# A change to a kernel

A Trainium2 kernel in Tile. Each change is traced through the code before it is run; then its result is given, and at the end why.

## The inputs

From the reference program:

~~~python
D_MODEL = 1024
BATCH = 1
SEQ = 256
DEPTH = 2
GRID_W = 64
CTX_LEN = 256
RWKV_WIDTH = D_MODEL // 2
RWKV_HEAD = 64
RWKV_HEADS = RWKV_WIDTH // RWKV_HEAD
DECAY_LORA = 64
ICLR_LORA = 64
GATE_LORA = 128
CONV_WIDTH = D_MODEL - RWKV_WIDTH
CONV_K = 3
LNX_EPS = 64e-5
DIFF_HEADS = 4
DIFF_HEAD = 64
DIFF_VHEAD = 2 * DIFF_HEAD
DIFF_WIDTH = DIFF_HEADS * DIFF_VHEAD
NA_HEADS = 8
NA_HEAD = 64
NA_WIDTH = NA_HEADS * NA_HEAD
NA_MAX_ROWS = 8
NA_COLS = 16
ROPE_BASE = 10000.0
Q_BLOCK = 128
SUBLN_EPS = 1e-5
N_GROUPS = 4
EXPERTS_PER_GROUP = 4
N_EXPERTS = N_GROUPS * EXPERTS_PER_GROUP
TOP_K_IN_GROUP = 2
D_EXPERT = 512
RMS_EPS = 1e-6
N_EVEN = (DEPTH + 1) // 2
N_ODD = DEPTH // 2
EVEN_WIDTHS = (RWKV_WIDTH, RWKV_WIDTH, RWKV_WIDTH, DECAY_LORA, DECAY_LORA, ICLR_LORA, ICLR_LORA, GATE_LORA, CONV_WIDTH, CONV_WIDTH, CONV_WIDTH)
EVEN_PROJ = sum(EVEN_WIDTHS)
ODD_PROJ = sum(ODD_WIDTHS)
kernel_name = 'hybrid_rwkv7_shortconv_diffattn_natten_hmoe'
F32 = jnp.float32
~~~

The reference program's inputs, by name, type and shape:

~~~text
x: float32 [1, 256, 1024]
c: float32 [1, 1024]
ctx: float32 [1, 256, 1024]
c_ctx: float32 [1024]
ada_w: float32 [2, 1024, 6144]
ada_b: float32 [2, 6144]
norm_g: float32 [2, 2, 1024]
final_g: float32 [1024]
ev_w_in: float32 [1, 1024, 3456]
ev_w_out: float32 [1, 1024, 1024]
ev_decay_w0: float32 [1, 2, 512]
ev_decay_up: float32 [1, 2, 64, 512]
ev_iclr_a0: float32 [1, 2, 512]
ev_iclr_up: float32 [1, 2, 64, 512]
ev_gate_up: float32 [1, 128, 512]
ev_k_k: float32 [1, 512]
ev_k_a: float32 [1, 512]
ev_r_k: float32 [1, 8, 64]
ev_lnx_w: float32 [1, 512]
ev_lnx_b: float32 [1, 512]
ev_conv_w: float32 [1, 3, 512]
od_w_in: float32 [1, 1024, 3072]
od_w_out: float32 [1, 1024, 1024]
od_lambda: float32 [1, 4, 64]
od_subln: float32 [1, 128]
od_rel_bias: float32 [1, 8, 15, 31]
moe_wg: float32 [2, 1024, 4]
moe_bg: float32 [2, 4]
moe_we: float32 [2, 1024, 16]
moe_be: float32 [2, 16]
moe_w1: float32 [2, 16, 1024, 512]
moe_w3: float32 [2, 16, 1024, 512]
moe_w2: float32 [2, 16, 512, 1024]
~~~

## The kernel

This version passes the check below. Parts that the changes do not touch are left out, as marked.

~~~python
import itertools
import math
from contextlib import ExitStack, contextmanager
import numpy as np
import concourse.bass as bass
import concourse.tile as tile
from concourse import mybir
from concourse._compat import with_exitstack
F32 = mybir.dt.float32
F32R = mybir.dt.float32r
BF16 = mybir.dt.bfloat16
I32 = mybir.dt.int32
# ... lines 13 to 15 left out
PSUM = bass.MemoryType.PSUM
DRAM = bass.MemoryType.DRAM
P = 128
D = 1024
# ... lines 20 to 31 left out
def host_consts():
# ... lines 33 to 39 left out
    c[:, C_TRI:C_TRI + 128] = p[:, None] < j[None]
    c[:, C_ONE:C_ONE + 128] = 1.0
    c[:, C_IOTA:C_IOTA + 128] = j[None]
    m = np.arange(64)
    c[:, C_PI:C_PI + 128] = 8 * (p[:, None] % 2) + j[None] // 16 == j[None] % 16
    c[:, C_BM:C_BM + 64] = (p[:, None] % 64) // 16 == m[None] // 16
    c[:, C_SMALL:C_SMALL + 4] = [4, 3, 2, 1]
    c[:, C_SMALL + 4:C_SMALL + 20] = np.arange(16)
# ... lines 48 to 55 stand in the diff
    p = np.arange(P)
    inv = np.float32(10000.0) ** (-np.arange(16, dtype=np.float32) / np.float32(16))
    t = np.arange(L)
    pos = np.stack([t // 64, t % 64]).astype(np.float32)
    ang = pos[(p % 64) // 32] * inv[p % 16][:, None]
    c[:, 0:256] = np.cos(ang)
    c[:, 256:512] = np.where(((p % 32) < 16)[:, None], -np.sin(ang), np.sin(ang))
    c[p, 512 + (p ^ 16)] = 1.0
# ... lines 64 to 77 left out
def host_arrays(x):
    names = ["x", "ctx", "ada_w", "ada_b", "norm_g", "final_g", "ev_w_in", "ev_w_out", "ev_decay_up", "ev_iclr_up",
             "ev_gate_up", "od_w_in", "od_w_out", "od_lambda", "od_subln", "moe_w1", "moe_w3", "moe_w2"]
# ... lines 81 to 90 left out
def tile_kernel(ctx: ExitStack, tc: tile.TileContext, I, out, stage=99, dbg=None):
    nc = tc.nc
    dbg = dbg or {}
    mm, act = nc.tensor.matmul, nc.scalar.activation
    V, G = nc.vector, nc.gpsimd
# ... lines 96 to 98 left out
    cp = ctx.enter_context(tc.tile_pool(name="cp", bufs=1))
    ring0 = ctx.enter_context(tc.tile_pool(name="ring", bufs=NRING))
    slots = [(ring0, "w", NRING, None)] * NRING
    turn = [0]
    halves = {}
    def unit(shape):
# ... lines 105 to 108 left out
        if half == 0:
            halves[tag] = pool.tile([P, 2, D], F32, tag=tag, name="w", bufs=n)
# ... lines 111 to 114 left out
    def psum(**banks):
        es_ps.close()
        psums.clear()
        pp = es_ps.enter_context(tc.tile_pool(name="pp", bufs=1, space=PSUM))
        psums.update({t: (pp, n) for t, n in banks.items()})
    dr = ctx.enter_context(tc.tile_pool(name="dr", bufs=1, space=DRAM))
# ... lines 121 to 127 left out
    def ps(nm, tag="ps"):
        pp, n = psums.get(tag) or psums["ps"]
        return pp.tile([P, 512], F32, tag=tag if tag in psums else "ps", name=nm, bufs=n)
# ... lines 131 to 144 left out
    def split(src, hi, lo):
        for inst in (act(hi, src, AF.Copy), V.tensor_tensor(lo, src, hi.bitcast(F32), op=ALU.subtract)):
            if token[0]:
                inorder(inst, token[0])
# ... lines 149 to 162 left out
    def ada_steps(l, g):
# ... lines 164 to 170 left out
        for k in range(8):
            for h in range(2):
                w = unit([1024])
                c0 = g * 2048 + h * 1024
                nc.sync.dma_start(w, I["ada_w"][l, k * 128:(k + 1) * 128, c0:c0 + 1024])
# ... lines 176 to 178 left out
                if (k, h) != (7, 1):
                    yield
        sb = abt
        V.tensor_tensor(sb, acc, abt, op=ALU.add)
# ... lines 183 to 188 left out
        else:
            for i in range(2):
                nc.gpsimd.dma_start(bass.AP(tensor=adaD.tensor, offset=adaD.offset + (l * 2 + i) * 6144 + g * 2048,
                                            ap=[[512, 4], [1, 512]]), sb[i:128:32])
        yield
    def ada_group(l, g):
        for _ in ada_steps(l, g):
            pass
    def bcast(pool, tag, l, i, v, bufs=1, n=D, off=0, dst=None):
        t = pool.tile([P, n], F32, tag=tag, name=tag, bufs=bufs) if dst is None else dst
        nc.gpsimd.dma_start(t, bass.AP(tensor=adaD.tensor, offset=adaD.offset + (l * 2 + i) * 6144 + v * D + off,
                                       ap=[[0, P], [1, n]]))
        return t
    def token_tile(xs, t):
        return xs[t // 2][:, t % 2, :]
    def norm_T(l, xs, npool, hhi, hlo, tags):
        xn = [cp.tile([P, 2, D], F32, tag=tg, name="xn") for tg in ("x3", "x4")]
        st = npool.tile([P, 4], F32, tag="st", name="st")
        for t in range(4):
            act(token_tile(xn, t), token_tile(xs, t), AF.Square, accum_out=st[:, t:t + 1])
        V.tensor_scalar(st, st, 1.0 / D, 1e-6, op0=ALU.mult, op1=ALU.add)
        act(st, st, AF.Sqrt)
        V.reciprocal(st, st)
        for t in range(4):
            V.tensor_scalar(token_tile(xn, t), token_tile(xs, t), st[:, t:t + 1], None, op0=ALU.mult)
        mcol = npool.tile([P, 2, 8], F32, tag="mcol", name="mcol")
        sc = adaC[:, 2:4, :, :].rearrange("p j m i -> p i (j m)")
        sh = adaC[:, 0:2, :, :].rearrange("p j m i -> p i (j m)")
        gcol = cols[:, PC["ng"] + l * 16:PC["ng"] + l * 16 + 8]
        for i in range(2):
            V.scalar_tensor_tensor(mcol[:, i, :], sc[:, i, :], 1.0, gcol, op0=ALU.add, op1=ALU.mult)
        for k in range(8):
            tp = ps("nT")
            for t in range(4):
                nc.tensor.transpose(tp[:, t * 128:(t + 1) * 128], token_tile(xn, t)[:, k * 128:(k + 1) * 128], ident)
            hf = npool.tile([P, 512], F32, tag=tags[k % 2], name="hf")
            for i in range(2):
                s = slice(256, 512) if i == 0 else slice(0, 256)
# ... lines 227 to 240 stand in the diff
            G.tensor_tensor(sc[i], sc[i], ngb, op=ALU.mult)
            G.tensor_tensor(sc[i], sc[i], ngb, op=ALU.add)
        for t in (2, 3, 0, 1):
            i, c = 1 if t < 2 else 0, slice(t * 128, t * 128 + 128)
            n, s = token_tile(xn, t), st[:, t, 0:1]
# ... lines 246 to 252 stand in the diff
            V.reciprocal(s, s)
            for g in range(2):
                hs = slice(g * 512, g * 512 + 512)
                V.scalar_tensor_tensor(n[:, hs], n[:, hs], s, sh[i][:, hs], op0=ALU.mult, op1=ALU.add)
                tp = ps("nT")
# ... lines 258 to 280 stand in the diff
            order = [(k, a) for k in range(8) for a in range(len(tiles))]
            for k, a in order if h == 0 else sorted(order, key=lambda o: (o[1], o[0])):
                c = slice(a * 128, a * 128 + 128)
                whi, wlo = ws[k]
                mm(accs[a], ohi[:, k, c], whi, start=(k == 0), stop=False)
                mm(accs[a], ohi[:, k, c], wlo, start=False, stop=False)
                mm(accs[a], olo[:, k, c], whi, start=False, stop=(k == 7))
                if k == 7:
                    t = tiles[a]
                    tt = pool.tile([P, 512], F32, tag="wt", name="wt", bufs=2)
                    V.tensor_tensor(tt, accs[a], g1[1 if t < 2 else 0], op=ALU.mult)
                    (G if h == 0 and a % 2 else V).tensor_tensor(token_tile(x1, t)[:, hs], tt, token_tile(x1, t)[:, hs],
                                                                 op=ALU.add)
                    done(a, h)
# ... lines 295 to 297 left out
    def moe(l, tiles, cap, ng, x1, pm, pn, hhi, hlo):
        NT, Z = len(tiles), 14 * cap
        nconds = 2 if l == 0 else 1
        yD = dr.tile([Z + P, D], F32, name="yD") if l == 0 else None
        hD = dr.tile([NT * P, D], F32, name=f"hD{l}")
# ... lines 303 to 311 left out
        nc.gpsimd.dma_start(rt, I["rt"][l])
        wge = rt[:, 0:160].rearrange("p (k n) -> p k n", k=8)
        lg = pm.tile([P, NT, 20], F32, name="lg")
        st = pm.tile([P, NT, 2], F32, name="st2")
        ngb = pn.tile([P, D], F32, tag="hT", name="ngb")
        nc.gpsimd.dma_start(ngb, bass.AP(tensor=I["norm_g"].tensor,
                                         offset=I["norm_g"].offset + (2 * l + 1) * D, ap=[[0, P], [1, D]]))
        sc2 = [bcast(pn, f"sc2{i}", l, i, 4) for i in range(nconds)]
        sh2 = [bcast(pn, f"sh2{i}", l, i, 3) for i in range(nconds)]
        for i in range(nconds):
            V.scalar_tensor_tensor(sc2[i], sc2[i], 1.0, ngb, op0=ALU.add, op1=ALU.mult)
        hold = {}
        def token_norm(a, h):
            t = tiles[a]
            i = 1 if t < 2 else 0
            hs_ = slice(h * 512, h * 512 + 512)
            if h == 0 and a % 2 == 0:
                hold[a // 2] = cp.tile([P, 2, D], F32, tag=("x4", "x3")[a // 2], name="hfs")
            hf, s = hold[a // 2][:, a % 2, :], st[:, a, 0:1]
            act(hf[:, hs_], token_tile(x1, t)[:, hs_], AF.Square, accum_out=st[:, a, h:h + 1])
            V.tensor_tensor(hf[:, hs_], token_tile(x1, t)[:, hs_], sc2[i][:, hs_], op=ALU.mult)
            if h == 0:
                return
            V.tensor_tensor(s, s, st[:, a, 1:2], op=ALU.add)
            V.tensor_scalar(s, s, 1.0 / D, 1e-6, op0=ALU.mult, op1=ALU.add)
# ... lines 337 to 340 left out
            for g in range(2):
                hs_ = slice(g * 512, g * 512 + 512)
# ... lines 343 to 346 left out
            acc2 = ps("rl", "rl")
            hT2 = pn.tile([P, D], F32, tag="hT", name="hT")
            for g in range(2):
                acc = ps("rT", "rT")
# ... lines 351 to 360 left out
        def route():
# ... lines 362 to 411 left out
            def rest():
                g_, s_ = T_([NT, 4], "g_"), T_([NT], "s_")
# ... lines 414 to 426 left out
                for j, f in enumerate((f1, f2)):
                    t16 = T_([NT, 16], f"t16{j}")
                    if l == 0:
# ... lines 430 to 434 left out
                        V.tensor_scalar(ra, ra, float(cap), None, op0=ALU.is_lt)
# ... lines 436 to 446 left out
                V.tensor_scalar(over, rk0, float(cap), None, op0=ALU.is_ge)
                V.tensor_tensor(over, over, comb, op=ALU.mult)
                V.tensor_scalar(cm, cm, float(cap), 16.0, op0=ALU.is_gt, op1=ALU.mult)
                V.tensor_copy(nexp, cm)
            return rest
        def experts(pe, ysb, rest, spare=None):
            N = ng * cap
            NG = 16 // ng
            groups = {}
            def lists(g):
                Pg = pe.tile([P, NT, N] if l == 0 else [P, NT, ng, 2, cap], F32R, tag="Pg", name="Pg")
                iota = cst[:, C_IOTA:C_IOTA + cap]
                for a in range(NT):
                    if l == 1:
                        V.tensor_tensor(Pg[:, a], iota[:, None, None, :].to_broadcast([P, ng, 2, cap]),
                                        rk[:, a, g * ng:(g + 1) * ng, None, None].to_broadcast([P, ng, 2, cap]),
                                        op=ALU.is_equal)
                    elif g == 0 or a % 2:
                        V.tensor_tensor(Pg[:, a].rearrange("p (e c) -> p e c", e=ng),
                                        iota[:, None, :].to_broadcast([P, ng, cap]),
                                        rk[:, a, g * ng:(g + 1) * ng, None].to_broadcast([P, ng, cap]), op=ALU.is_equal)
                    else:
                        for e in range(ng):
                            G.tensor_scalar(Pg[:, a, e * cap:(e + 1) * cap], iota, rk[:, a, g * ng + e:g * ng + e + 1],
                                            None, op0=ALU.is_equal)
                XT = [pe.tile([P, 8, N], dt, tag=f"XT{i}", name="XT", bufs=2)
                      for i, dt in enumerate((F32R, F32R) if l == 0 else (F32,))]
                groups[g] = (Pg, XT)
            def gather(g, k):
# ... lines 476 to 481 left out
                if l == 0:
                    split(acc[:, 0:N], XT[0][:, k], XT[1][:, k])
                else:
                    act(XT[0][:, k], acc[:, 0:N], AF.Copy)
            def start0(e, es_, XT):
                hs = []
                for m in ("moe_w1", "moe_w3"):
                    acc = ps("h", "h")
# ... lines 490 to 497 stand in the diff
                            mm(acc[0:cap, :], XT[0][:, k, es_], whi[:, kk_], start=(k == 0), stop=False)
                            mm(acc[0:cap, :], XT[0][:, k, es_], wlo[:, kk_], start=False, stop=False)
                            mm(acc[0:cap, :], XT[1][:, k, es_], whi[:, kk_], start=False, stop=(k == 7))
                        if hh < 3 or m == "moe_w1":
                            yield
                gg = pe.tile([P, 512], F32, tag="gg", name="gg", bufs=l + 1)
                act(gg[0:cap], hs[0], AF.Silu)
                V.tensor_tensor(gg[0:cap], gg[0:cap], hs[1], op=ALU.mult)
                yield gg
            def finish0(e, gg):
                acc = ps("gT", "gT")
                for f in range(4):
                    nc.tensor.transpose(acc[:, f * cap:(f + 1) * cap], gg[0:cap, f * 128:(f + 1) * 128],
                                        ident[0:cap, 0:cap])
                gT = [pe.tile([P, 4, cap], F32R, tag=f"gT{i}", name="gT", bufs=2) for i in range(2)]
                split(acc[:, 0:4 * cap].rearrange("p (f c) -> p f c", f=4), *gT)
                y = [ps("y0", "y"), ps("y1", "y")]
# ... lines 515 to 528 stand in the diff
                for hh in range(4):
                    ws = [wload(I[m][l, e, hh * 256:(hh + 1) * 256, :], 2, 512) for m in ("moe_w1", "moe_w3")]
                    for kk_ in range(2):
                        k = hh * 2 + kk_
                        for j in range(2):
                            mm(acc[64 * j:64 * j + 64, :], XT[0][:, k, es_], ws[j][:, kk_, :],
                               start=(k == 0), stop=(k == 7))
                    if hh < 3:
                        yield
# ... lines 538 to 540 left out
                yield gg
            def finish1(e, gg):
                acc = ps("gT", "gT")
                for f in range(4):
                    nc.tensor.transpose(acc[:, f * cap:(f + 1) * cap], gg[64:128, f * 128:(f + 1) * 128],
                                        ident[64:128, 64:128])
                gT = pe.tile([P, 4, cap], F32, tag="gT", name="gT", bufs=2)
                act(gT, acc[:, 0:4 * cap].rearrange("p (f c) -> p f c", f=4), AF.Copy)
                y = ps("y0", "y")
                for f in range(4):
                    w = unit([1024])
                    nc.sync.dma_start(w, I["moe_w2"][l, e, f * 128:(f + 1) * 128, :])
                    for h in range(2):
                        mm(y[64 * h:64 * h + 64, :], gT[:, f, :], w[:, h * 512:(h + 1) * 512],
# ... lines 555 to 557 left out
            def beyond(room):
# ... lines 559 to 564 left out
                with tc.For_i(0, n, 1) as e:
                    V.tensor_copy(oc[:, :, None], over[:, :, bass.ds(e, 1)])
                    for a, t in enumerate(tiles):
                        nc.sync.dma_start(hb, hD[a * P:(a + 1) * P, :])
                        for k in range(8):
                            acc = ps("fT", "gT")
# ... lines 571 to 573 left out
                        for f in range(4):
                            for j, m in enumerate(("moe_w1", "moe_w3")):
                                nc.sync.dma_start(wb, I[m][l, bass.ds(e, 1), :, f * 128:(f + 1) * 128]
# ... lines 577 to 584 left out
                            acc = ps("fT", "gT")
                            nc.tensor.transpose(acc[:, 0:128], gb, ident)
                            V.tensor_copy(gTb, acc[:, 0:128])
                            nc.sync.dma_start(w2b, I["moe_w2"][l, bass.ds(e, 1), f * 128:(f + 1) * 128, :]
# ... lines 589 to 591 left out
                        for h in range(2):
                            hs_ = slice(h * 512, (h + 1) * 512)
                            V.scalar_tensor_tensor(hb[:, hs_], y[h], oc[:, a:a + 1], g2[t][:, hs_],
                                                   op0=ALU.mult, op1=ALU.mult)
                            V.tensor_tensor(token_tile(x1, t)[:, hs_], hb[:, hs_], token_tile(x1, t)[:, hs_], op=ALU.add)
            def begin(e):
                g, j = divmod(e, ng)
                return start(e, slice(j * cap, (j + 1) * cap), groups[g][1])
# ... lines 600 to 607 left out
            def add_y(t, hs_, y, tt, eng=V):
                V.tensor_tensor(tt, y, g2[t][:, hs_], op=ALU.mult)
                eng.tensor_tensor(token_tile(x1, t)[:, hs_], tt, token_tile(x1, t)[:, hs_], op=ALU.add)
            def all0():
                zt = ysb[:, 1, :]
                G.memset(zt, 0.0)
                nc.gpsimd.dma_start(yD[Z:Z + P, :], zt)
                rooms = []
                order = [(2, 2), (3, 3), (0, 0), (1, 1)]
                r = slice(0, cap)
                steps = begin(0)
                for e in range(16):
                    g, j = divmod(e, ng)
                    if j == 0 and g + 1 < NG:
                        lists(g + 1)
                    if e == 15:
# ... lines 624 to 630 stand in the diff
                                G.tensor_tensor(token_tile(x1, t), y0, token_tile(x1, t), op=ALU.add)
                    else:
                        for gg in steps:
                            pass
                        token[0] = "last" if e == 14 else None
                        steps = begin(e + 1)
                        next(steps)
                        token[0] = None
                    if e == 13:
# ... lines 640 to 642 left out
                        for i in range(2):
                            acc = ps("PT", "gT")
                            for a in range(NT):
                                one = groups[NG - 1][0][:, a, N - (2 - i) * cap:N - (1 - i) * cap].bitcast(F32)
# ... lines 647 to 653 left out
                    if e < 14:
# ... lines 655 to 657 left out
                        nc.gpsimd.dma_start(yD[e * cap:(e + 1) * cap, :], o[r, :])
                    else:
                        for h in range(2):
                            weighted(y[h], sw[r, e - 14:e - 13], yhi(e - 14, h)[r], ylo(e - 14, h)[r])
                    gather_next(e)
                    if e == 12:
                        for t in [cp.tile([P, 2, D], F32, tag="x3", name="room")] + [
                                pe.tile([P, N * 8 // D, D], F32, tag=f"XT{i}", name="room", bufs=2) for i in range(2)]:
# ... lines 666 to 675 stand in the diff
                    for h in range(2):
                        acc = ps("sc", "h")
                        for i in range(2):
                            mm(acc, PT[r, i, a], yhi(i, h)[r], start=(i == 0), stop=False)
                            mm(acc, PT[r, i, a], ylo(i, h)[r], start=False, stop=(i == 1))
                        hs_ = slice(h * 512, h * 512 + 512)
                        add_y(t, hs_, acc, ysb[:, a % 2, hs_])
            def all1():
                accs = [[ps("ac", "acc") for _ in range(2)] for _ in range(2)]
                def places(g):
                    PT = pe.tile([P, ng, NT, 128], F32R, tag="PT", name="PT", bufs=2)
                    sw = pe.tile([P, ng], F32, tag="sw", name="sw", bufs=2)
                    for j in range(ng):
                        acc = ps("PT", "gT")
                        ones_ = [groups[g][0][:, a, j].rearrange("p i c -> p (i c)").bitcast(F32) for a in range(NT)]
                        for a, one in enumerate(ones_):
                            nc.tensor.transpose(acc[:, a * 128:(a + 1) * 128], one, ident)
                        for a, one in enumerate(ones_):
# ... lines 694 to 699 left out
                for e in range(16):
# ... lines 701 to 707 left out
                    if e < 15:
                        steps = begin(e + 1)
                        next(steps)
# ... lines 711 to 713 left out
                    for a in range(2):
                        for h in range(2):
                            r = slice(64 * h, 64 * h + 64)
# ... lines 717 to 721 left out
                    if e == 12:
                        rooms = []
                        for t in (cp.tile([P, 2, D], F32, tag="x3", name="room"),
                                  pe.tile([P, 2, D], F32, tag="XT0", name="room", bufs=2)):
                            rooms += [t[:, i, :] for i in range(2)]
                        beyond(rooms)
                warm(AF.Sqrt, yhi)
                for a, t in enumerate(tiles):
                    for h in range(2):
                        add_y(t, slice(h * 512, h * 512 + 512), accs[a][h],
# ... lines 732 to 736 left out
            g2t = cp.tile([P, 2, D], F32, tag="x4", name="g2t")
# ... lines 738 to 742 left out
    psum(ps=3, pj=2, lv=2, ad=1)
    ada_group(0, 0)
    es_rw = ctx.enter_context(ExitStack())
    pP = es_rw.enter_context(tc.tile_pool(name="pP", bufs=1))
    rT, kT, vT, kkn = (pP.tile([P, 4, 512], F32, tag=t, name=t) for t in ("rT", "kT", "vT", "kkn"))
# ... lines 748 to 779 left out
    def features(step):
# ... lines 781 to 786 left out
        AR = AR4[step % 4]
# ... lines 788 to 791 left out
        G.tensor_tensor(sw, Lp, sw, op=ALU.subtract)
# ... lines 793 to 808 left out
        for hp in range(2):
# ... lines 810 to 813 left out
    def gram(step):
        AR, BK = st_[step]["AR"], st_[step]["BK"]
        AT = (cp.tile([P, 2, 8, 128], F32, tag="x3", name="AT") if step % 3 == 2 else
              cp.tile([P, 2, 8, 128], F32, tag="x", name="AT", bufs=2))
# ... lines 818 to 831 left out
        for hp in range(2):
# ... lines 833 to 838 left out
    def inverse(step):
        AT = st_[step]["AT"]
        NK, Q = NK2[step % 2], Q3[step % 3]
        xs = dr.tile([8, P, 16], F32, tag="xs", name="xs", bufs=2)
        for hp in range(2):
# ... lines 844 to 847 left out
        for hp in range(2):
# ... lines 849 to 852 left out
        nc.sync.dma_start(X, bass.AP(tensor=xs.tensor, offset=xs.offset, ap=[[256, 64], [0, 2], [1, 256]]))
# ... lines 854 to 868 left out
        nc.sync.dma_start(bass.AP(tensor=xt.tensor, offset=xt.offset + 16384, ap=[[128, 128], [1, 128]]), TT)
# ... lines 870 to 884 left out
        for n, hp, rs in both:
# ... lines 886 to 889 left out
        for n, hp, rs in both:
# ... lines 891 to 894 left out
        for n, hp, rs in both:
            mm(acc[rs, n * 64:(n + 1) * 64], Y[:, n], Q[:, n, hp], start=True, stop=True)
        for hp in range(2):
# ... lines 898 to 900 left out
        for n, hp, rs in both:
# ... lines 902 to 907 left out
        for n, hp, rs in both:
            mm(acc[lo32[hp], n * 32:(n + 1) * 32], Y2[hi32[hp], n], Q[hi32[hp], n, hp, 32:64], start=True, stop=True)
        for hp, r0 in enumerate(lo32):
            act(Q[r0, :, hp, 32:64], v8(acc[r0, 0:256]), AF.Copy)
        st_[step]["Q"] = Q
    def values(step):
        AT = st_[step]["AT"]
        UV = pR2[0].tile([P, 8, 2, 64], F32, tag="UV", name="UV", bufs=2)
        for hp in range(2):
# ... lines 917 to 940 left out
    def chain(step):
# ... lines 942 to 951 left out
        for n, hp, rs, cs in both:
# ... lines 953 to 956 left out
        if step < 7:
# ... lines 958 to 960 left out
            S = pR2[0].tile([P, 512], F32, tag="S", name="S", bufs=2)
            src = acc
            if step > 0:
                V.tensor_tensor(S, acc, S0, op=ALU.add)
                src = S
# ... lines 966 to 969 left out
        for n, hp, rs, cs in both:
# ... lines 971 to 980 left out
    with ExitStack() as es:
        pA = es.enter_context(tc.tile_pool(name="pA", bufs=1))
        hh = [pA.tile([P, 4, 512], F32R, name=f"hh{i}") for i in range(3)]
        hh.append(pP.tile([P, 4, 512], F32R, tag="y", name="hh3"))
# ... lines 985 to 990 left out
        def proj(c0, n, evac):
# ... lines 992 to 994 left out
            for i in range(n):
                acc = ps("pj", "pj")
                for h in range(2):
                    whi = pA.tile([P, 4, 128], F32R, tag="whi", name="whi", bufs=3)
                    wlo = pA.tile([P, 4, 128], F32R, tag="wlo", name="wlo", bufs=3)
# ... lines 1000 to 1021 left out
        act(kkn, kkn, AF.Exp, scale=-0.5)
# ... lines 1023 to 1026 left out
        AR4.append(cp.tile([P, 8, 2, 128], F32, tag="x4", name="AR"))
# ... lines 1028 to 1057 left out
        for _ in ahead:
# ... lines 1059 to 1063 left out
    psum(ps=2, pc=2, y=1, lv=1, vt=1, ad=1)
    pR2.append(es_r2.enter_context(tc.tile_pool(name="pR2", bufs=1)))
    yT = pP.tile([P, 4, 512], F32, tag="y", name="yT")
    ahead = itertools.chain(ada_steps(1, 1), ada_steps(1, 2))
    Q3.append(pR2[0].tile([P, 8, 2, 64], F32, name="Q2"))
# ... lines 1069 to 1072 left out
    AR4.append(pR2[0].tile([P, 8, 2, 128], F32, name="AR3"))
# ... lines 1074 to 1093 left out
    def readout(half):
        hs = slice(half * 256, half * 256 + 256)
        v2 = lambda a: a.rearrange("p (q t) -> p q t", q=2)
        ts = []
        for g in range(2):
            qs = slice(2 * g, 2 * g + 2)
            acc = ps("mu")
            for q in range(2):
                mm(acc[:, q * 256:(q + 1) * 256], BO, yT[:, 2 * g + q, hs], start=True, stop=True)
            V.scalar_tensor_tensor(yT[:, qs, hs], v2(acc), -1.0 / 64, yT[:, qs, hs], op0=ALU.mult, op1=ALU.add)
            t1 = pR1.tile([P, 512], F32, tag=("Lp", "E2")[g], name="t1")
            act(v2(t1), yT[:, qs, hs], AF.Square)
# ... lines 1106 to 1108 left out
            ts.append((qs, t1, acc))
# ... lines 1110 to 1113 left out
        for qs, t1, acc in ts:
            y = yT[:, qs, hs]
            G.tensor_tensor(v2(t1), v2(t1), rT[:, qs, hs], op=ALU.mult)
            V.tensor_tensor(y, y, v2(t1), op=ALU.mult)
            V.tensor_tensor(y, y, kT[:, qs, hs], op=ALU.add)
    for step in range(8):
# ... lines 1120 to 1130 left out
        for _ in range(5):
            next(ahead, None)
# ... lines 1133 to 1137 left out
    lmb = cp.tile([P, 4, 64], F32, name="lmb")
    nc.scalar.dma_start(lmb, bass.AP(tensor=I["od_lambda"].tensor, offset=I["od_lambda"].offset,
                                     ap=[[0, P], [1, 256]]))
    lam = cp.tile([P, 2], F32, name="lam")
# ... lines 1142 to 1146 left out
    V.tensor_scalar(lam[:, 0:1], lam[:, 0:1], -LI, None, op0=ALU.add)
    slb = cp.tile([P, P], F32, name="slb")
    nc.scalar.dma_start(slb, bass.AP(tensor=I["od_subln"].tensor, offset=I["od_subln"].offset, ap=[[0, P], [1, P]]))
    V.tensor_scalar(slb, slb, 1.0 - LI, None, op0=ALU.mult)
    skew = dr.tile([8, 7, 64, 127], F32, name="skew")
    for h in range(8):
        nc.gpsimd.dma_start(skew[h], bass.AP(tensor=I["relb"].tensor, offset=I["relb"].offset + (h * 15 + 4) * 127,
                                             ap=[[127, 7], [0, 64], [1, 127]]))
# ... lines 1155 to 1160 stand in the diff
        x1 = [cp.tile([P, 2, D], F32, tag="x", name="x1", bufs=2) for _ in range(2)]
        for i, nm in enumerate(("ctx", "x")):
            nc.gpsimd.dma_start(x1[i], I[nm][0].rearrange("(t p) d -> p t d", p=P))
        ohi = pO.tile([P, 8, 512], F32R, name="ohi")
        olo = pO.tile([P, 8, 512], F32R, name="olo")
        for j in range(4):
            cv = pO.tile([P, 512], F32, tag="cv", name="cv", bufs=1)
            nc.scalar.dma_start(cv, cvD[:, j, :])
            split(cv, ohi[:, 4 + j, :], olo[:, 4 + j, :])
            split(yT[:, j, :], ohi[:, j, :], olo[:, j, :])
# ... lines 1171 to 1177 stand in the diff
            nc.sync.dma_start(dbg["x1"][:, 2 * i:2 * i + 2, :], x1[i])
    if stage <= 3:
        return
    psum(ps=1, h=3, ga=1, gT=1, y=2)
    with tc.tile_pool(name="pe0", bufs=1) as pe:
        ysb = pP.tile([P, 2, D], F32, tag="y", name="ysb")
        with more_ring(*[(pe, "w", 3, None)] * 3):
            def spare():
                a, b, c = (pP.tile([P, 4, 512], F32R, tag=t, name="spare") for t in ("vT", "kkn", "rT"))
# ... lines 1187 to 1196 stand in the diff
            nc.sync.dma_start(dbg["x2"][:, 2 * i:2 * i + 2, :], x1[i])
    if stage <= 4:
        return
    Wd = I["od_w_in"][0]
    es_m = ctx.enter_context(ExitStack())
    pm = es_m.enter_context(tc.tile_pool(name="pm1", bufs=1))
    mhi = pm.tile([P, 2, D], F32R, name="mhi")
    pX = es_m.enter_context(tc.tile_pool(name="pX", bufs=1))
    def xtile(shape, dt=F32):
        return pX.tile([P] + shape, dt, tag="w", name="xw", bufs=NX)
    es_n = ctx.enter_context(ExitStack())
    pB = es_n.enter_context(tc.tile_pool(name="pB", bufs=1))
    nqT = pB.tile([P, 4, 256], F32, name="nqT")
    nkT = pB.tile([P, 4, 512], F32, name="nkT")
    nv = pB.tile([P, 4, 512], F32, name="nv")
    ohi = pB.tile([P, 8, 256], F32R, name="ohi1")
    olo = pB.tile([P, 8, 256], F32R, name="olo1")
    def transpose4(src, dst):
        acc = ps("t4", "t4")
        for k in range(4):
            nc.tensor.transpose(acc[:, k * 128:(k + 1) * 128], src[:, k * 128:(k + 1) * 128], ident)
        act(dst, acc.rearrange("p (k q) -> p k q", k=4), AF.Copy)
    with ExitStack() as es:
        pA = es.enter_context(tc.tile_pool(name="pA1", bufs=1))
# ... lines 1221 to 1244 stand in the diff
                acc = ps("pj", "pj")
                for k in range(8):
                    mm(acc[:, 0:n], whi[:, k, :], khi[k][:, 512 - n:], start=(k == 0), stop=False)
                    mm(acc[:, 0:n], whi[:, k, :], klo[k][:, 512 - n:], start=False, stop=False)
                    mm(acc[:, 0:n], wlo[:, k, :], khi[k][:, 512 - n:], start=False, stop=(k == 7))
                evac(i, acc)
        def proj_tok(c0, dst):
# ... lines 1252 to 1259 stand in the diff
                    for t in range(4):
                        c = slice(t * 128, t * 128 + 128)
                        mm(accs[t], khi[k][:, c], whi[:, kk_], start=(k == 0), stop=False)
                        mm(accs[t], khi[k][:, c], wlo[:, kk_], start=False, stop=False)
                        mm(accs[t], klo[k][:, c], whi[:, kk_], start=False, stop=(k == 7))
            for t in range(4):
                act(dst(t), accs[t], AF.Copy)
# ... lines 1267 to 1273 stand in the diff
        def ev_dq(i, acc):
            act(dqT[:, i, :], acc[:, 0:256], AF.Copy)
            rope(dqT[:, i, :])
        def ev_dk(i, acc):
# ... lines 1278 to 1283 stand in the diff
        for qt in range(2):
            qs = slice(qt * 128, qt * 128 + 128)
            ob = pA.tile([P, 512], F32, tag="ob", name="ob", bufs=2)
            for h in range(4):
                es_ = []
                sm = pA.tile([P, 4], F32, tag="sm", name="sm", bufs=4)
                for m in range(2):
                    rs = slice(64 * m, 64 * m + 64)
# ... lines 1292 to 1295 left out
                    e_ = pA.tile([P, 512], F32, tag=f"e{m}", name=f"e{m}", bufs=2)
                    act(e_, acc, AF.Exp, scale=0.125, bias=sm[:, m:m + 1], accum_out=sm[:, 2 + m:3 + m])
                    es_.append(e_)
# ... lines 1299 to 1302 left out
                wT = pA.tile([P, 4, 128], F32, tag="wT", name="wT", bufs=2)
                transpose4(es_[0], wT)
                oacc = ps("do", "t4")
                for k in range(4):
                    mm(oacc[:, 0:128], wT[:, k, :], dv[:, k, h * 128:(h + 1) * 128],
                       start=(k == 0), stop=(k == 3))
                act(ob[:, h * 128:(h + 1) * 128], oacc[:, 0:128], AF.Copy)
            ss = pA.tile([P, 4], F32, tag="ss", name="ss", bufs=2)
            sq = pA.tile([P, 512], F32, tag="wT", name="sq", bufs=2)
            for h in range(4):
                act(sq[:, h * 128:(h + 1) * 128], ob[:, h * 128:(h + 1) * 128], AF.Square, accum_out=ss[:, h:h + 1])
            V.tensor_scalar(ss, ss, 1.0 / 128, 1e-5, op0=ALU.mult, op1=ALU.add)
            act(ss, ss, AF.Sqrt)
            V.reciprocal(ss, ss)
# ... lines 1317 to 1330 stand in the diff
            pTs = []
# ... lines 1332 to 1342 stand in the diff
                    sm = pT.tile([P, 2], F32, tag="sn", name="sn", bufs=4)
                    V.tensor_reduce(sm[:, 0:1], s_, axis=AX, op=ALU.max)
                    V.tensor_scalar(sm[:, 0:1], sm[:, 0:1], -1.0, None, op0=ALU.mult)
# ... lines 1346 to 1360 stand in the diff
            split(nT, ohi[:, 4 + q, :], olo[:, 4 + q, :])
        psum(ps=1, wo=2, rT=2, rl=1)
# ... lines 1363 to 1372 stand in the diff
    if stage <= 5:
        return
    psum(ps=1, acc=4, h=2, y=1)
    with tc.tile_pool(name="pe1", bufs=1) as pe:
        fg = cp.tile([P, 2, D], F32, tag="x", name="fg", bufs=2)[:, 0, :]
        nc.scalar.dma_start(fg, bass.AP(tensor=I["final_g"].tensor, offset=I["final_g"].offset, ap=[[0, P], [1, D]]))
        with more_ring(*[(pe, "w", NE1, None)] * NE1):
# ... lines 1380 to 1382 left out
    es_rw.close()
    st = cp.tile([P, 2, 2], F32, name="stf")
    sq = cp.tile([P, 2, D], F32, tag="x3", name="sq")
    for t in range(2):
        xt_, s = x1[1][:, t, :], st[:, t, 0:1]
        for h in range(2):
            hs = slice(h * 512, h * 512 + 512)
            act(sq[:, t, hs], xt_[:, hs], AF.Square, accum_out=st[:, t, h:h + 1])
            (V if h else G).tensor_tensor(xt_[:, hs], xt_[:, hs], fg[:, hs], op=ALU.mult)
        V.tensor_tensor(s, s, st[:, t, 1:2], op=ALU.add)
        V.tensor_scalar(s, s, 1.0 / D, 1e-6, op0=ALU.mult, op1=ALU.add)
        act(s, s, AF.Sqrt)
        V.reciprocal(s, s)
        for h in range(2):
            hs = slice(h * 512, h * 512 + 512)
            if h:
                act(xt_[:, hs], xt_[:, hs], AF.Copy, scale=s)
            else:
                V.tensor_scalar(xt_[:, hs], xt_[:, hs], s, None, op0=ALU.mult)
            (nc.sync if h else nc.scalar).dma_start(out[t * P:(t + 1) * P, hs], xt_[:, hs])
def kernel(**inputs):
# ... lines 1404 to 1406 left out
    arrays, I = {}, {}
    for name, a in host_arrays({k: np.asarray(v) for k, v in inputs.items()}).items():
        arrays[f"in_{name}_dram"] = a
        I[name] = nc.dram_tensor(f"in_{name}_dram", a.shape, mybir.dt.from_np(a.dtype), kind="ExternalInput").ap()
    o = nc.dram_tensor("out_0_dram", (1, L, D), F32, kind="ExternalOutput").ap()
    with tile.TileContext(nc) as tc:
        tile_kernel(tc, I, o[0])
    return _run(nc, [arrays], core_ids=[0]).results[0]["out_0_dram"]
~~~

## The check

Each version is built for the chip and then run in the instruction-level simulator with its race detector on. The run must end, and the outputs must be finite and agree with the reference within bounds. A version can fail by a data race, a semaphore race, a deadlock, NaN or inf, wrong values, a read of memory that it has not written, or a refusal by the build. The simulator fills memory that was never written with NaN and refuses most reads of bytes that still belong to an earlier tile. Tile gives a tile its slot at its first write; tiles of one tag take their slots in the order in which the code first writes them, while other ready work may be reordered; a deadlock over slots is found when the kernel is built.

## Change 1, to the kernel above

~~~diff
--- before.py
+++ after.py
@@ -48,8 +48,7 @@
     return c
 NRING = 5
 NX = 3
-NW1 = 6
-NE1 = 9
+NE1 = 3
 NC1 = 704
 def host_consts1():
     c = np.zeros((P, NC1), np.float32)
@@ -227,14 +226,13 @@
                 act(hf[:, s], tp[:, s], AF.Identity, scale=mcol[:, i, k:k + 1], bias=sh[:, i, k:k + 1])
             split(hf, hhi[k], hlo[k])
         return xn
-    def norm_T1(x, npool, khi, klo):
-        st = npool.tile([P, 4, 2], F32, name="st")
-        xn = [cp.tile([P, 2, D], F32, tag=tg, name="xn") for tg in ("x3", "x4")]
-        ngb = xn[0][:, 1, :]
+    def norm_T1(x, pool, khi, klo):
+        st = pool.tile([P, 4, 2], F32, name="st")
+        xn = [cp.tile([P, 2, D], F32, tag=tg, name="xn") for tg in ("x4", "x3")]
+        ngb = xn[1][:, 1, :]
         nc.scalar.dma_start(ngb, bass.AP(tensor=I["norm_g"].tensor, offset=I["norm_g"].offset + 2 * D,
                                          ap=[[0, P], [1, D]]))
-        sc, sh = [[t[:, i, :] for i in range(2)] for t in (npool.tile([P, 2, D], F32, tag=tg, name=tg, bufs=2)
-                                                           for tg in ("XT0", "XT1"))]
+        sc, sh = [[pW.tile([P, D], F32, tag=tg, name=tg, bufs=3) for i in range(2)] for tg in ("whi", "wlo")]
         for i in range(2):
             bcast(None, None, 1, i, 1, dst=sc[i])
             bcast(None, None, 1, i, 0, dst=sh[i])
@@ -246,7 +244,7 @@
             for h in range(2):
                 hs = slice(h * 512, h * 512 + 512)
                 act(n[:, hs], token_tile(x, t)[:, hs], AF.Square, accum_out=st[:, t, h:h + 1])
-                G.tensor_tensor(n[:, hs], token_tile(x, t)[:, hs], sc[i][:, hs], op=ALU.mult)
+                (V if h else G).tensor_tensor(n[:, hs], token_tile(x, t)[:, hs], sc[i][:, hs], op=ALU.mult)
             V.tensor_tensor(s, s, st[:, t, 1:2], op=ALU.add)
             V.tensor_scalar(s, s, 1.0 / D, 1e-6, op0=ALU.mult, op1=ALU.add)
             act(s, s, AF.Sqrt)
@@ -258,23 +256,21 @@
                 for k in range(4):
                     nc.tensor.transpose(tp[:, k * 128:(k + 1) * 128], n[:, (4 * g + k) * 128:(4 * g + k + 1) * 128], ident)
                 split(tp.rearrange("p (k t) -> p k t", k=4), khi[g][:, :, c], klo[g][:, :, c])
-        return xn
-    def out_proj(l, Wo, tiles, pool, ohi, olo, x1, done, late=None):
+            if t == 3:
+                yield xn
+        yield
+    def split_tiles():
+        return (pW.tile([P, 2, 512], F32R, tag=t, name=t, bufs=3) for t in ("whi", "wlo"))
+    def out_proj(l, Wo, tiles, pool, ohi, olo, x1, done, late):
         for h in range(2):
             hs = slice(h * 512, h * 512 + 512)
             g1 = [bcast(pool, f"g1{i}", l, i, 2, n=512, off=h * 512) for i in range(2 if l == 0 else 1)]
             ws = []
             for kh in range(4):
                 w = wload(Wo[kh * 256:(kh + 1) * 256, hs], 2, 512)
-                for kk_ in range(2):
-                    k = 2 * kh + kk_
-                    if late and h and k > 3:
-                        whi, wlo = late(k)
-                    else:
-                        whi, wlo = (pool.tile([P, 512], F32R, tag=t, name=t, bufs=NW1 if late else 8)
-                                    for t in ("whi", "wlo"))
-                    split(w[:, kk_, :], whi, wlo)
-                    ws.append((whi, wlo))
+                whi, wlo = late if (h, kh) == (1, 3) else split_tiles()
+                split(w, whi, wlo)
+                ws += [(whi[:, i], wlo[:, i]) for i in range(2)]
             if h:
                 warm(AF.Sqrt, ws[-1][0])
             accs = [ps("wo", "wo") for _ in tiles]
@@ -490,8 +486,7 @@
                     hs.append(acc[0:cap, :])
                     for hh in range(4):
                         w = wload(I[m][l, e, hh * 256:(hh + 1) * 256, :], 2, 512)
-                        whi = pe.tile([P, 2, 512], F32R, tag="whi", name="whi", bufs=3)
-                        wlo = pe.tile([P, 2, 512], F32R, tag="wlo", name="wlo", bufs=3)
+                        whi, wlo = split_tiles()
                         split(w, whi, wlo)
                         for kk_ in range(2):
                             k = hh * 2 + kk_
@@ -515,14 +510,12 @@
                 for f in range(4):
                     w = unit([1024])
                     nc.sync.dma_start(w, I["moe_w2"][l, e, f * 128:(f + 1) * 128, :])
-                    whi = pe.tile([P, 1024], F32R, tag="whi", name="w2hi", bufs=3)
-                    wlo = pe.tile([P, 1024], F32R, tag="wlo", name="w2lo", bufs=3)
-                    split(w, whi, wlo)
+                    whi, wlo = split_tiles()
+                    split(w.rearrange("p (h c) -> p h c", h=2), whi, wlo)
                     for h in range(2):
-                        hs_ = slice(h * 512, (h + 1) * 512)
-                        mm(y[h][0:cap, :], gT[0][:, f, :], whi[:, hs_], start=(f == 0), stop=False)
-                        mm(y[h][0:cap, :], gT[0][:, f, :], wlo[:, hs_], start=False, stop=False)
-                        mm(y[h][0:cap, :], gT[1][:, f, :], whi[:, hs_], start=False, stop=(f == 3))
+                        mm(y[h][0:cap, :], gT[0][:, f, :], whi[:, h], start=(f == 0), stop=False)
+                        mm(y[h][0:cap, :], gT[0][:, f, :], wlo[:, h], start=False, stop=False)
+                        mm(y[h][0:cap, :], gT[1][:, f, :], whi[:, h], start=False, stop=(f == 3))
                 return [y[h][0:cap, :] for h in range(2)]
             def start1(e, es_, XT):
                 acc = ps("h", "h")
@@ -624,7 +617,7 @@
                         for n, gg in enumerate(steps):
                             if n > 2:
                                 a, t = order[n - 3]
-                                y0, y1 = rooms[2 * a:2 * a + 2]
+                                y0, y1 = rooms[2 * (n - 3):2 * (n - 3) + 2]
                                 inorder(act(y0, y0, AF.Copy, scale=wk[:, 0, a:a + 1]))
                                 inorder(V.scalar_tensor_tensor(y0, y1, wk[:, 1, a:a + 1], y0, op0=ALU.mult, op1=ALU.add))
                                 inorder(V.tensor_tensor(y0, y0, g2[t], op=ALU.mult))
@@ -666,10 +659,10 @@
                             rooms += [t[:, i, :] for i in range(t.shape[1])]
                         beyond(rooms)
                     if e == 13:
-                        for a, t in order:
+                        for n, (a, t) in enumerate(order):
                             for j in range(2):
                                 nc.gpsimd.indirect_dma_start(
-                                    out=rooms[2 * a + j], out_offset=None, in_=yD,
+                                    out=rooms[2 * n + j], out_offset=None, in_=yD,
                                     in_offset=bass.IndirectOffsetOnAxis(ap=idx[:, j, a:a + 1], axis=0))
                 warm(AF.Sqrt, yhi(1, 1)[r])
                 for a, t in order:
@@ -1155,6 +1148,7 @@
     es_r2.close()
     es_r1.close()
     psum(ps=1, wo=4, rT=2, rl=1)
+    pW = es_rw.enter_context(tc.tile_pool(name="pW", bufs=1))
     es_m = ctx.enter_context(ExitStack())
     pm = es_m.enter_context(tc.tile_pool(name="pm0", bufs=1))
     with tc.tile_pool(name="pO", bufs=1) as pO:
@@ -1171,7 +1165,8 @@
         hh = [pP.tile([P, 2, D], F32R, tag=t, name="hh") for t in ("vT", "kkn", "rT", "kT")]
         hhi, hlo = ([hh[2 * i + a // 2][:, a % 2, :] for a in range(4)] for i in range(2))
         token_norm, route, experts = moe(0, [0, 1, 2, 3], 96, 4, x1, pm, pO, hhi, hlo)
-        out_proj(0, I["ev_w_out"][0], [0, 1, 2, 3], pO, ohi, olo, x1, token_norm)
+        out_proj(0, I["ev_w_out"][0], [0, 1, 2, 3], pO, ohi, olo, x1, token_norm,
+                 [pO.tile([P, 2, 512], F32R, name=f"late{i}") for i in range(2)])
         rest = route()
     if "x1" in dbg:
         for i in range(2):
@@ -1187,10 +1182,6 @@
                 return (lambda i, h: a[:, 2 * i + h]), (lambda i, h: b[:, 2 * i + h]), \
                     c[:, 0:2, :].rearrange("p i (a t) -> p i a t", a=4)
             experts(pe, ysb, rest, spare)
-        psum(ps=2, pj=4, t4=2)
-        kt = [[pP.tile([P, 4, 512], F32R, tag=t, name=t) for t in tags] for tags in (("rT", "kT"), ("vT", "kkn"))]
-        khi, klo = ([t[k // 4][:, k % 4, :] for k in range(8)] for t in kt)
-        xn = norm_T1(x1, pe, *kt)
     es_m.close()
     if "x2" in dbg:
         for i in range(2):
@@ -1221,24 +1212,18 @@
         dqT = xtile([4, 256])
         dkT = [xtile([2, 512]) for _ in range(2)]
         dv = pP.tile([P, 4, 512], F32, tag="y", name="dv")
-        Bm = [t.rearrange("p a (h r c) -> p (a h) r c", r=4, c=64) for t in xn]
+        kt = [[pP.tile([P, 4, 512], F32R, tag=t, name=t) for t in tags] for tags in (("rT", "kT"), ("vT", "kkn"))]
+        khi, klo = ([t[k // 4][:, k % 4, :] for k in range(8)] for t in kt)
+        norm = norm_T1(x1, pA, *kt)
+        xn = next(norm)
         c1 = pA.tile([P, NC1], F32, name="c1")
         nc.scalar.dma_start(c1, I["cst1"])
-        for qt in range(2):
-            for rl in range(2):
-                for rk_ in range(4):
-                    src = bass.AP(tensor=skew.tensor, offset=skew.offset + (rk_ - 2 * qt - rl + 3) * 64 * 127 + 63,
-                                  ap=[[126, 64], [7 * 64 * 127, 8], [1, 64]])
-                    nc.gpsimd.dma_start(Bm[qt][64 * rl:64 * rl + 64, :, rk_, :], src)
-            G.tensor_tensor(Bm[qt].rearrange("p h r c -> p (h r) c"), Bm[qt].rearrange("p h r c -> p (h r) c"),
-                            c1[:, 640:704][:, None, :].to_broadcast([P, 32, 64]), op=ALU.add)
         def proj1(c0, n, evac):
             for i in range(4):
                 if i % 2 == 0:
                     ws = [wload(Wd[h * 512:(h + 1) * 512, c0 + i * 128:c0 + i * 128 + 256], 4, 256)
                           for h in range(2)]
-                whi = pA.tile([P, 8, 128], F32R, tag="whi", name="whi", bufs=2)
-                wlo = pA.tile([P, 8, 128], F32R, tag="wlo", name="wlo", bufs=2)
+                whi, wlo = (t.rearrange("p a (k f) -> p (a k) f", f=128) for t in split_tiles())
                 for h in range(2):
                     split(ws[h][:, :, (i % 2) * 128:(i % 2 + 1) * 128], whi[:, 4 * h:4 * h + 4, :],
                           wlo[:, 4 * h:4 * h + 4, :])
@@ -1252,8 +1237,7 @@
             accs = [ps("pv", "pj") for _ in range(4)]
             for h in range(4):
                 w = wload(Wd[h * 256:(h + 1) * 256, c0:c0 + 512], 2, 512)
-                whi = pA.tile([P, 2, 512], F32R, tag="whi", name="vhi", bufs=2)
-                wlo = pA.tile([P, 2, 512], F32R, tag="wlo", name="vlo", bufs=2)
+                whi, wlo = split_tiles()
                 split(w, whi, wlo)
                 for kk_ in range(2):
                     k = 2 * h + kk_
@@ -1267,7 +1251,7 @@
         def rope(x):
             acc = ps("rp", "t4")
             mm(acc[:, 0:256], c1[:, 512:640], x, start=True, stop=True)
-            t = pA.tile([P, 256], F32, tag="rt_", name="rt_", bufs=2)
+            t = pA.tile([P, 256], F32, tag="rt_", name="rt_", bufs=1)
             V.tensor_tensor(t, acc[:, 0:256], c1[:, 256:512], op=ALU.mult)
             V.tensor_tensor(x, x, c1[:, 0:256], op=ALU.mult)
             V.tensor_tensor(x, x, t, op=ALU.add)
@@ -1278,6 +1262,16 @@
             act(dkT[i // 2][:, i % 2, :], acc, AF.Copy)
             rope(dkT[i // 2][:, i % 2, 256:512])
         proj1(0, 256, ev_dq)
+        next(norm)
+        Bm = [t.rearrange("p a (h r c) -> p (a h) r c", r=4, c=64) for t in xn]
+        for qt in range(2):
+            for rl in range(2):
+                for rk_ in range(4):
+                    src = bass.AP(tensor=skew.tensor, offset=skew.offset + (rk_ - 2 * qt - rl + 3) * 64 * 127 + 63,
+                                  ap=[[126, 64], [7 * 64 * 127, 8], [1, 64]])
+                    nc.gpsimd.dma_start(Bm[qt][64 * rl:64 * rl + 64, :, rk_, :], src)
+            G.tensor_tensor(Bm[qt].rearrange("p h r c -> p (h r) c"), Bm[qt].rearrange("p h r c -> p (h r) c"),
+                            c1[:, 640:704][:, None, :].to_broadcast([P, 32, 64]), op=ALU.add)
         proj1(1536, 256, lambda i, acc: act(nqT[:, i, :], acc[:, 0:256], AF.Copy))
         proj1(512, 512, ev_dk)
         proj_tok(1024, lambda t: dv[:, t, :])
@@ -1317,14 +1311,15 @@
             for h in range(4):
                 hs = slice(h * 128, (h + 1) * 128)
                 V.scalar_tensor_tensor(ob[:, hs], ob[:, hs], ss[:, h:h + 1], slb, op0=ALU.mult, op1=ALU.mult)
-            oT = pA.tile([P, 4, 128], F32, tag="oT", name="oT", bufs=1)
+            oT = pA.tile([P, 4, 128], F32, tag="wT", name="oT", bufs=2)
             transpose4(ob, oT)
             split(oT, ohi[:, 0:4, qs], olo[:, 0:4, qs])
         proj1(2048, 512, lambda i, acc: act(nkT[:, i, :], acc, AF.Copy))
         proj_tok(2560, lambda t: nv[:, t, :])
     es_x = ctx.enter_context(ExitStack())
     es_x.enter_context(more_ring(*[(pX, "w", NX, None)] * NX,
-                                 *[(pP, tag, 1, h) for tag in ("rT", "kT", "vT", "kkn", "y") for h in range(2)]))
+                                 *[(pP, tag, 1, h) for tag in ("rT", "kT", "vT", "kkn", "y") for h in range(2)],
+                                 *[(pW, t, 3, None) for t in ("whi", "wlo") for _ in range(3)]))
     psum(ps=3, t4=2, no=1, wo=2)
     with tc.tile_pool(name="pT", bufs=1) as pT:
         for q in range(4):
@@ -1332,11 +1327,14 @@
             for hp in range(2):
                 h = 2 * q + hp
                 rs = slice(64 * hp, 64 * hp + 64)
+                s2 = pW.tile([P, 2, 512], F32, tag="whi", name="s_", bufs=3)
+                pTt = pW.tile([P, 2, 4, 128], F32, tag="wlo", name="pTt", bufs=3)
+                pTs.append(pTt)
                 for qt in range(2):
                     qs = slice(qt * 128, qt * 128 + 128)
                     acc = ps("ns")
                     mm(acc, nqT[rs, q, qs], nkT[rs, q, :], start=True, stop=True)
-                    s_ = pT.tile([P, 512], F32, tag="whi", name="s_", bufs=NW1)
+                    s_ = s2[:, qt]
                     act(s_[:, 0:256], acc[:, 0:256], AF.Copy, scale=0.125)
                     V.scalar_tensor_tensor(s_[:, 256:512], acc[:, 256:512], 0.125,
                                            Bm[qt][:, h].rearrange("p r c -> p (r c)"), op0=ALU.mult, op1=ALU.add)
@@ -1346,15 +1344,13 @@
                     act(s_, s_, AF.Exp, bias=sm[:, 0:1], accum_out=sm[:, 1:2])
                     V.reciprocal(sm[:, 1:2], sm[:, 1:2])
                     V.tensor_scalar(s_, s_, sm[:, 1:2], None, op0=ALU.mult)
-                    pTt = pT.tile([P, 4, 128], F32, tag="wlo", name="pTt", bufs=NW1)
-                    transpose4(s_, pTt)
-                    pTs.append(pTt)
+                    transpose4(s_, pTt[:, qt])
             acc_o = ps("no", "no")
             for qt in range(2):
                 for k in range(4):
                     for hp in range(2):
                         mm(acc_o[64 * hp:64 * hp + 64, qt * 128:qt * 128 + 128],
-                           nv[:, k, (2 * q + hp) * 64:(2 * q + hp) * 64 + 64], pTs[2 * hp + qt][:, k, :],
+                           nv[:, k, (2 * q + hp) * 64:(2 * q + hp) * 64 + 64], pTs[hp][:, qt, k, :],
                            start=(k == 0), stop=(k == 3))
             nT = pT.tile([P, 256], F32, tag="nT", name="nT", bufs=2)
             act(nT, acc_o[:, 0:256], AF.Copy)
@@ -1363,10 +1359,8 @@
         mlo = cp.tile([P, 2, D], F32R, tag="x3", name="mlo")
         token_norm, route, experts = moe(1, [2, 3], 64, 4, x1, pm, pT, [mhi[:, a, :] for a in range(2)],
                                          [mlo[:, a, :] for a in range(2)])
-        lt = [pB.tile([P, 4, 512], F32R, tag=t, name="wlate") for t in ("nkT", "nv")]
-        def late(k):
-            return tuple(t[:, k - 4, :] for t in lt)
-        out_proj(1, I["od_w_out"][0], [2, 3], pT, ohi, olo, x1, token_norm, late)
+        out_proj(1, I["od_w_out"][0], [2, 3], pT, ohi, olo, x1, token_norm,
+                 [pB.tile([P, 2, 512], F32R, tag=t, name="late") for t in ("nqT", "nkT")])
         rest = route()
     es_n.close()
     dump("x3", x1[1])
~~~

### Trace

1. Hunks in order.
 - Constants: `NW1` removed, `NE1` 9 to 3.
 - `norm_T1`: now a generator; `xn` tags swapped to x4, x3; `sc`/`sh` move to `pW` tags `whi`/`wlo`; half of the products move from GpSimd to VectorE.
 - `split_tiles` (new): `[P, 2, 512]` F32R pairs in `pW`, 3 bufs per tag. `out_proj` uses it, with `late` for (h, kh) = (1, 3).
 - `start0`/`finish0`: weight splits come from `split_tiles`.
 - `all0`: rooms indexed by position in `order`.
 - `pW` opened on `es_rw`; two `late` tiles in `pO`.
 - After `experts(pe, ysb, rest, spare)`: four statements go, `psum(ps=2, pj=4, t4=2)`, `kt`, `khi, klo`, `xn`.
 - pA1: `kt`, `norm` and the `Bm` fill are placed here; `proj1`, `proj_tok` use `split_tiles`; `rt_` has 1 buf; `oT` shares tag `wT`.
 - `es_x`: six `pW` slots join the ring; `s_`, `pTt` live in `pW`; `late` for layer 1 in `pB`.

2. Rooms. The gather writes `rooms[2 * n + j]` for `n, (a, t) in enumerate(order)`; the reader takes `order[n - 3]` and `rooms[2 * (n - 3):...]`. `start0` yields 4 times for w1, 3 for w3, then `gg`: 8. One was consumed by `next(steps)`, so n runs 0..6 and n - 3 runs 0..3. There are 2 + 3 + 3 = 8 rooms (N = 384, 384*8/1024 = 3). Both sides agree, and `idx[:, j, a:a + 1]` and `wk[..., a]` still go by `a`.

3. `out_proj`. h = 0 is k-major: pair 0 (k = 0, 1) is finished by all accumulators before k = 6 is needed, so the fourth pair can take its slot out of three. h = 1 is a-major in the code: accumulator 0 needs all eight k while accumulators 1 to 3 still hold pair 0, so a fourth pair in the same tag would wait until all of them have read pair 0. `late if (h, kh) == (1, 3)` puts it elsewhere. This closes for layer 0. In layer 1 the ring also holds `pW` slots; if the eighth load fell on one, the slots held by pairs 0..2 would block it. The code of `unit` and `more_ring` that picks the slot is left out, so this stays open.

4. `norm_T1`. `ngb = xn[1][:, 1, :]` is the place of token tile 3. It is read only by the GpSimd multiply and add on `sc[i]`, both before the token loop; t = 3 overwrites it later, and Tile orders that WAR. The generator stops after t = 2, 3, so columns 256..511 of `khi`/`klo` are written. `proj1(0, 256, ev_dq)` reads `khi[k][:, 512 - n:]`, n = 256: exactly these. The second `next(norm)` writes columns 0..255 before `proj1(512, 512, ev_dk)` reads them. The `Bm` fill follows the last transposes. The data flow closes.

5. `pW` slots during the split norm. `sc[0]` is last used at t = 3; `sc[1]` stays until tiles 0, 1, after `proj1(0, ...)` in the code. Three slots minus one leaves two for the projection pairs, each freed after its own matmuls, when slots come from a free pool. No cycle shows here.

6. The removed `psum`. It set up the banks for the norm and the projections. Which layout is in force in pA1 now? The preceding call printed is `psum(ps=1, h=3, ga=1, gT=1, y=2)`. Between it and pA1 the lines of `es_m`, `mhi`, `pX`, `es_n`, `pB`, `transpose4` and `pA` are printed, with no `psum`; neither do the added lines contain one. The next is `psum(ps=3, t4=2, no=1, wo=2)`, after the `with` of pA1. The lines omitted at the end of `experts` cannot be inspected; the old code set the layout itself straight after that call.

7. How does `ps` treat the missing names? `pp, n = psums.get(tag) or psums["ps"]`, and the tag becomes `tag if tag in psums else "ps"`. So `pj` and `t4` raise no KeyError: every such tile goes to tag `ps`, bufs 1, one bank.

8. `proj1` with one bank. `acc = ps("pj", "pj")` gets 24 matmuls, then `evac` copies it out, and only then does `rope` take a new `ps` tile. One live at a time, so progress is possible. The norm's `tp` is likewise finished before the next is written. Slow, but these close.

9. `proj_tok(1024, ...)` with one bank. `accs = [ps("pv", "pj") for _ in range(4)]` names four tiles of tag `ps` with one slot. Creating them takes no slot; the first write does. First trip, h = 0, kk_ = 0, k = 0: t = 0 writes `accs[0]`, which takes the bank. t = 1 writes `accs[1]` with `start=True`: it must wait until `accs[0]` is released, after `act(dst(0), accs[0], AF.Copy)`, itself after `accs[0]` gets k = 7.

10. Could the scheduler run all of `accs[0]` first? k = 0..7 on t = 0 needs the pairs of h = 0, 1, 2, 3. `split_tiles` has 3 slots per tag. Pair 0 (k = 0, 1) is read by `mm(accs[1], khi[k][:, c], whi[:, kk_], ...)` and by accumulators 2 and 3, so it cannot be released while `accs[1]` has no bank. Pairs 1 and 2 are held in the same way. Pair 3 therefore has no slot, `accs[0]` never reaches k = 6, the copy-out never becomes ready, and the bank stays taken. The cycle is: accs[1] first write, accs[0] release, accs[0] at k = 6, pair 3 slot, pair 0 release, accs[1]. No order of ready work breaks it.

11. Is the bank idle elsewhere? Banks for `h`, `ga`, `gT` and `y` exist, yet the fallback names only `ps`, so they do not help. The Trainium skill's PSUM page gives 8 banks of 2 KiB per partition; 1+3+1+1+2 = 8 are all assigned, and a `[P, 512]` F32 tile fills one.

12. Remaining places. pT replaces 24 KiB of `whi`/`wlo` (6*2*2 KiB) by `pW`'s 2*3*4 KiB; pe1 gives up 6 units of 4 KiB. pA1 loses 16 KiB of splits, 1 KiB of `rt_` and 2 KiB of `oT` against the 24 KiB resident; its total cannot be formed. `s2` and `pTt` are 4 KiB each, with two `pTt` live out of 3. Layer 1 `late` reuses `nqT` (4 KiB) and `nkT`, after their score matmuls.

13. Weighing. The slot cycle in step 10 holds on every schedule and rests on printed lines; it is met when Tile schedules the code, before any simulated value. The ring question in step 3 and the pA1 space are only possible, though a space refusal would also fall in the build. The forecast is a deadlock found by the build at the first `proj_tok`, because the bank layout with four `pj` banks was deleted together with the early norm.

Verdict before the run: it deadlocks (chance of passing: 4 in 100).

### Result

The version deadlocked.

~~~text
DeadlockException: Deadlock detected!
Tile w_11293 (needed by I-11294, InstDMACopy from kernel.py::139) is waiting for a slot of tag 'rT' of pool 'pP' (bufs=1); all of that tag's slots are held by rT_9186.
Tile w_11315 (needed by I-11316, InstDMACopy from kernel.py::545) is waiting for a slot of tag 'vT' of pool 'pP' (bufs=1); all of that tag's slots are held by vT_9188.
Tile w_11308 (needed by I-11309, InstDMACopy from kernel.py::545) is waiting for a slot of tag 'kT' of pool 'pP' (bufs=1); all of that tag's slots are held by kT_9187.
Tile w_11346 (needed by I-11347, InstDMACopy from kernel.py::139) is waiting for a slot of tag 'kkn' of pool 'pP' (bufs=1); all of that tag's slots are held by kkn_9189.
Tile w_10941 (needed by I-10942, InstDMACopy from kernel.py::139) is waiting for a slot of tag 'w' (without tag= or offset=, a tile's tag is its name) of pool 'pX' (bufs=3); all of that tag's slots are held by xw_9182, xw_9183, xw_9184.
Tile whi_9874 (needed by I-9876, InstActivation from kernel.py::145) is waiting for a slot of tag 'whi' (without tag= or offset=, a tile's tag is its name) of pool 'pW' (bufs=3); all of that tag's slots are held by whi_9784, whi_9814, whi_9844.
Tile pv_9779 (needed by I-9791, InstMatmult from kernel.py::1246) is waiting for a slot of tag 'ps' of pool 'pp' (bufs=1); all of that tag's slots are held by pv_9778.
Tile w_10332 (needed by I-10333, InstDMACopy from kernel.py::139) is waiting for a slot of tag 'w' (without tag= or offset=, a tile's tag is its name) of pool 'ring' (bufs=5); all of that tag's slots are held by w_10192, w_10194, w_10260, w_10262, w_9872.
If the tiles on a line above must be live at the same time, raise bufs= for their tag or give some of them another tag.
  line 1406, in kernel: with tile.TileContext(nc) as tc:
~~~

## Trying a fix

Steps 6 to 10 found this. pv_9779 is `accs[1]`, kept from tag `ps` (bufs=1) by pv_9778, `accs[0]`; whi_9874 is pair 3, kept out by whi_9784, whi_9814 and whi_9844. The deleted `psum(ps=2, pj=4, t4=2)` must return before pA1.

~~~diff
--- before.py
+++ after.py
@@ -1190,4 +1190,5 @@
         return
     Wd = I["od_w_in"][0]
+    psum(ps=2, pj=4, t4=2)
     es_m = ctx.enter_context(ExitStack())
     pm = es_m.enter_context(tc.tile_pool(name="pm1", bufs=1))
~~~

With four `pj` banks, all four accumulators of `proj_tok` take their first write, so pair 0 is released after k = 1 and pair 3 gets its slot. The banks come to 2 + 4 + 2 = 8. The norm, now inside pA1, uses the same layout. The open risk is step 3: in layer 1 a late weight load might fall on a `pW` slot, and left-out lines decide that. A pass is likely. Chance of passing: 84 in 100.

The patched version passed the check.

The pass confirms that the returned layout clears the deadlock and that the open ring and space questions do not stop this version; it was not run on a chip. The patch cures the fault for the check: four accumulators now have four banks. It gives up no part of the change, since only the layout call returns. The try says that the call must return before pA1, which is stricter than needed: by step 8 the norm and `proj1` get by with one bank, so the call need only stand before the first `proj_tok`.

## Why change 1 failed

The rule that decides is `psums.get(tag) or psums["ps"]`: a name missing from the layout falls back silently to `ps` instead of failing. Accumulators in tiles of their own that a loop interleaves need a slot each when the weight slots cannot hold the whole k range. Before the change, `psum(ps=2, pj=4, t4=2)` stood ahead of the early norm and protected `proj_tok` as well. The load waits on the ring's tags are likely consequences of the same cycle.

On a chip. The build stops while the instructions are being ordered, so no program exists and nothing reaches a chip.

The trace in hindsight. Steps 6 to 10 decided it, and they hold. Step 6 rested on left-out lines of `experts`; the bufs=1 in the message bears it out.

Step 3 left the layer 1 ring slots open because `unit` and `more_ring` are not printed, and step 12 left the pA1 space open. The patched version keeps both pieces of code and passes, so neither stops the build or the check. Step 5 assumed a free pool of slots; the patched version keeps the split norm in `pW` as it was, and no cycle shows there.

To carry over. When a block that moves also carried a `psum(...)` layout call, check which layout holds at the new place and count the slots each `ps(...)` tag gets there. Here an unknown tag falls back to one shared bank instead of failing, and four interleaved accumulators cannot live on it while the weight slots hold only three of the four pairs.
